# A change to a kernel

A Trainium2 kernel in Tile. Each change is traced through the code before it is run; then its result is given, and at the end why.

## The inputs

From the reference program:

~~~python
D_MODEL = 1024
BATCH = 1
SEQ = 1024
DEPTH = 1
DEC_BATCH = 1
DEC_SEQ = 32
PAST_LEN = 512
CHUNK = 64
N_META = 16
Q_BLOCK = 128
SB_HEADS = 8
SB_HEAD_DIM = 64
SB_WIDTH = SB_HEADS * SB_HEAD_DIM
HG_HEADS = 4
HG_HEAD_DIM = 128
HG_WIDTH = HG_HEADS * HG_HEAD_DIM
D_FF = 2816
EPS = 1e-6
IN_SPLITS = [SB_WIDTH, SB_WIDTH, SB_WIDTH, HG_WIDTH, HG_WIDTH, HG_WIDTH, HG_WIDTH, D_MODEL, D_MODEL]
N_IN = sum(IN_SPLITS)
kernel_name = 'streaming_stickbreak_hgrn2_macaron'
_drawn_inputs = setup_inputs
def setup_inputs(seed: int = 0) -> dict:
    key = jax.random.key(seed)
    ks = jax.random.split(key, 32)
    nrm = lambda k, s, sc: jax.random.normal(k, s, jnp.float32) * sc
    gain = lambda k, s: 1.0 + 0.02 * jax.random.normal(k, s, jnp.float32)
    L_cache = N_META + PAST_LEN
    return {
        'x_prompt': nrm(ks[0], (BATCH, SEQ, D_MODEL), 1.0),
        'x_sample': nrm(ks[1], (DEC_BATCH, DEC_SEQ, D_MODEL), 1.0),
        'cache_sb_k': nrm(ks[2], (DEPTH, DEC_BATCH, L_cache, SB_HEADS, SB_HEAD_DIM), 1.0),
        'cache_sb_v': nrm(ks[3], (DEPTH, DEC_BATCH, L_cache, SB_HEADS, SB_HEAD_DIM), 1.0),
        'state_hgrn': nrm(ks[4], (DEPTH, DEC_BATCH, HG_HEADS, HG_HEAD_DIM, HG_HEAD_DIM), 0.5),
        'meta_tokens': nrm(ks[5], (N_META, D_MODEL), 1.0),
        'ffn1_norm': gain(ks[6], (DEPTH, D_MODEL)),
        'ffn1_w_gate': nrm(ks[7], (DEPTH, D_MODEL, D_FF), D_MODEL ** -0.5),
        'ffn1_w_up': nrm(ks[8], (DEPTH, D_MODEL, D_FF), D_MODEL ** -0.5),
        'ffn1_w_down': nrm(ks[9], (DEPTH, D_FF, D_MODEL), D_FF ** -0.5),
        'mix_norm': gain(ks[10], (DEPTH, D_MODEL)),
        'w_in': nrm(ks[11], (DEPTH, D_MODEL, N_IN), D_MODEL ** -0.5),
        'b_gate': nrm(ks[12], (DEPTH, 2 * D_MODEL), 0.02),
        'hg_lb_logits': nrm(ks[13], (DEPTH + 1, HG_WIDTH), 0.1),
        'hg_out_norm': gain(ks[14], (DEPTH, HG_WIDTH)),
        'w_branch_a': nrm(ks[15], (DEPTH, SB_WIDTH, D_MODEL), SB_WIDTH ** -0.5),
        'w_branch_b': nrm(ks[16], (DEPTH, HG_WIDTH, D_MODEL), HG_WIDTH ** -0.5),
        'w_out': nrm(ks[17], (DEPTH, D_MODEL, D_MODEL), D_MODEL ** -0.5),
        'ffn2_norm': gain(ks[18], (DEPTH, D_MODEL)),
        'ffn2_w_gate': nrm(ks[19], (DEPTH, D_MODEL, D_FF), D_MODEL ** -0.5),
        'ffn2_w_up': nrm(ks[20], (DEPTH, D_MODEL, D_FF), D_MODEL ** -0.5),
        'ffn2_w_down': nrm(ks[21], (DEPTH, D_FF, D_MODEL), D_FF ** -0.5),
        'final_norm': gain(ks[22], (D_MODEL,)),
    }
def setup_inputs(seed=0):
    import zlib
    import numpy as np
    out = dict(_drawn_inputs(seed))
    spreads = {}
    factors = {'ffn1_norm': 5.47,
     'b_gate': 22.554,
     'hg_out_norm': 64.0,
     'ffn2_norm': 8.0,
     'final_norm': 7.965,
     'cache_sb_k': 8.0,
     'cache_sb_v': 6.738}
    for name, (base, spread) in spreads.items():
        noise = np.random.default_rng([zlib.crc32(name.encode()), seed]).standard_normal(out[name].shape)
        drawn = base * np.exp(spread * noise) if base else spread * noise
        out[name] = __import__('jax').numpy.asarray(drawn.astype(out[name].dtype))
    for name, factor in factors.items():
        out[name] = (out[name] * factor).astype(out[name].dtype)
    return out
~~~

## The kernel

This version passes the check below. Parts that the changes do not touch are left out, as marked.

~~~python
from contextlib import ExitStack
import numpy as np
import concourse.bass as bass
import concourse.tile as tile
from concourse import mybir
from concourse._compat import with_exitstack
F32 = mybir.dt.float32
F32R = mybir.dt.float32r
BF16 = mybir.dt.bfloat16
AF = mybir.ActivationFunctionType
ALU = mybir.AluOpType
AX = mybir.AxisListType
P = 128
D = 1024
KC = D // P
N_META = 16
SEQ = 1024
NS = 32
T = N_META + SEQ + NS
SAMP0 = N_META + SEQ
TT = ((0, 400), (400, 384), (784, 288))
TD = ((16, 384), (400, 384), (784, 288))
# ... lines 23 to 26 left out
HD = 64
HG = 4
L_CACHE = 528
EPS = 1e-6
NEG = -1.0e30
COL_QA, COL_KA, COL_VA, COL_ZF, COL_IH, COL_QH, COL_G, COL_GA, COL_GB = (
    0, 512, 1024, 1536, 2048, 2560, 3072, 3584, 4608)
BL = 32
GW = 384
LEVELS = (64, 32, 16, 8, 4, 2, 1)
NF = len(LEVELS) - 1
def _constants():
    ident = np.eye(P, dtype=np.float32)
# ... lines 40 to 42 left out
    sample = np.tile(causal[:NS, :NS], (4, 1))
    s = np.arange(BL)
    masks = []
    for L in LEVELS[2:]:
        same = (s[:, None] // (2 * L)) == (s[None, :] // (2 * L))
        left = (s[:, None] // L) % 2 == 0
        right = (s[None, :] // L) % 2 == 1
        masks.append((same & left & right).astype(np.float32))
    masks.append(np.eye(BL, dtype=np.float32))
    masks = np.tile(np.stack(masks, 1).reshape(BL, NF * BL), (4, 1))
    return np.ascontiguousarray(
        np.concatenate([ident, ones, causal, sample, masks], 1))
C_ID, C_ON, C_CA, C_SM, C_HG, C_END = 0, 128, 256, 384, 416, 416 + NF * BL
BANKS = {"mm": 2, "z": 4, "tr": 1, "o": 1}
def rev(ap):
    last = ap.ap[-1]
    return bass.AP(ap.tensor, ap.offset + (last[1] - 1) * last[0],
                   [list(x) for x in ap.ap[:-1]] + [[-last[0], last[1]]])
@with_exitstack
def tile_encoder_step(ctx, tc, x_prompt, x_sample, cache_k, cache_v, state_hgrn, meta_tokens,
                      ffn1_norm, ffn1_w_gate, ffn1_w_up, ffn1_w_down, mix_norm, w_in, b_gate,
                      hg_lb_logits, hg_out_norm, w_branch_a, w_branch_b, w_out,
# ... lines 65 to 71 stand in the diff
        load = A.preload_act_table_set(name).ins
        for i in table["used"]:
            tc.add_manual_dep(load, i.name, order, reason="table")
        table["set"], table["used"], table["name"] = load, [], name
    def act(out, in_, func, **more):
        i = A.activation(out, in_, func, **more).ins
        tc.add_manual_dep(i, table["set"].name, order, reason="table")
        table["used"].append(i)
    base = ctx.enter_context(tc.tile_pool(name="base", bufs=1))
    wp = ctx.enter_context(tc.tile_pool(name="wp", bufs=3))
    psum = ctx.enter_context(tc.tile_pool(name="psum", bufs=2, space=bass.MemoryType.PSUM))
    dram = ctx.enter_context(tc.tile_pool(name="dram", bufs=1, space=bass.MemoryType.DRAM))
    rot = [0]
    def bank(tag=None, rotate=False):
        if rotate:
            tag = ("mm", "z", "mm", "z", "tr", "z", "o", "z")[rot[0] % 8]
            rot[0] += 1
        return psum.tile([P, 512], F32, tag=tag, name=f"ps_{tag}", bufs=BANKS[tag])
    cst = base.tile([P, C_CA], F32, name="cst")
    nc.sync.dma_start(cst, const[:, :C_CA])
    cst2 = base.tile([P, C_END - C_CA], F32, name="cst2")
    ident = cst[:, C_ID:C_ID + P]
    causal = cst2[:, :P]
    smask = cst2[:, C_SM - C_CA:C_SM - C_CA + NS]
# ... lines 96 to 99 left out
    identb = base.tile([P, P], BF16, name="identb")
    causalb = base.tile([P, P], BF16, name="causalb")
    epsb = base.tile([P, 1], F32, name="epsb")
    V.memset(epsb, EPS)
    oneb = base.tile([P, 1], F32, name="oneb")
    V.memset(oneb, 1.0)
    functions("natural_log_exp_and_others")
    class Wide:
        def __init__(self, tag, dt):
            self.tiles = [base.tile([P, KC, n], dt, tag=f"{tag}{j}", name=f"{tag}{j}")
                          for j, (_, n) in enumerate(TT)]
# ... lines 111 to 117 left out
    def weights(parts, own=None):
        raw = wp.tile([P, D], F32, tag="raw", name="raw", bufs=2)
        n = 0
        for src, k in parts:
            m = src.shape[-1]
            dst = raw[:, n:n + k * m]
            if k > 1:
                nc.sync.dma_start(dst.rearrange("p (k m) -> p k m", k=k),
                                  src.rearrange("(k p) m -> p k m", p=P))
            else:
                nc.sync.dma_start(dst, src)
            n += k * m
        if own is None:
            hi = wp.tile([P, D], F32R, tag="whi", name="whi")
            lo = wp.tile([P, D], F32R, tag="wlo", name="wlo")
        else:
            hi, lo = own()
        A.activation(hi, raw, AF.Copy)
        V.tensor_tensor(lo, raw, hi.bitcast(F32), op=ALU.subtract)
        return hi, lo
    mark = [None]
    def products(ps, n, terms):
        last = len(terms) - 1
        for j, (wh, wl, xh, xl) in enumerate(terms):
            PE.matmul(ps[:, :n], wh, xh, start=(j == 0), stop=False)
            PE.matmul(ps[:, :n], wh, xl, start=False, stop=False)
            mark[0] = PE.matmul(ps[:, :n], wl, xh, start=False, stop=(j == last)).ins
    def ktile(w, k):
        return w[:, k * P:(k + 1) * P]
    def split(dst_h, dst_l, src):
        A.activation(dst_h, src, AF.Copy)
        V.tensor_tensor(dst_l, src, dst_h.bitcast(F32), op=ALU.subtract)
    width = [TW]
    def normalise(pool, srcs, xh, xl, j, R, t0, n):
# ... lines 152 to 158 left out
        for first, last, eng in ((0, 5, G), (5, KC, V)):
# ... lines 160 to 171 left out
        waiting.append(finish)
    waiting = []
    def finish_one():
        while waiting:
            waiting.pop(0)()
# ... lines 177 to 182 left out
        act(y, y, AF.Exp, scale=-0.5)
        G.tensor_tensor(ms, ms, y, op=ALU.mult)
        G.tensor_tensor(ms, ms, y, op=ALU.mult)
# ... lines 186 to 193 left out
    def ffn(pool, tiles, acc, xh, xl, R, w_gate, w_up, w_down, own, final, after, opening, later=None):
# ... lines 195 to 204 left out
            def gate(t0, n, tag=None):
                return dot(gh, gl, t0, n, tag)
# ... lines 207 to 250 left out
    xh, xl = big("xh", F32R), big("xl", F32R)
    R = base.tile([P, T], F32, tag="R", name="R")
    x1_dram = dram.tile([P, KC, T], F32, name="x1_dram")
    gate_dram = dram.tile([16, P, T], F32, name="gate_dram")
    with tc.tile_pool(name="f1", bufs=2) as pool:
        parts = [(meta_tokens, 0, N_META)]
# ... lines 257 to 261 left out
        def load(t0, n):
            loaded[t0] = []
            for src, c, r in parts:
                if t0 <= c < t0 + n:
                    tag = slots.pop(0)
                    xt = pool.tile([P, D], F32, tag=tag, name="xt", bufs=depth[tag])
                    nc.sync.dma_start(xt[:r], src)
                    loaded[t0].append((xt, c - t0, r))
# ... lines 270 to 325 left out
        def spread(r1, t0, n):
            ps = bank("z")
            diag = pool.tile([P, width[0]], F32, tag="tot", name="tot", bufs=2)
# ... lines 329 to 332 left out
        def own():
            hi = pool.tile([P, D], F32R, tag="dh", name="dh", bufs=2)
            lo = pool.tile([P, D], F32R, tag="dl", name="dl", bufs=2)
# ... lines 336 to 338 left out
        R1 = base.tile([P, T], F32, tag="R", name="R")
# ... lines 340 to 356 left out
        oab = big("acc", F32)
        xh, xl, R = xh1, xl1, R1
        def project(col, evac, tiles=TT):
            project_all([(col, evac)], tiles)
        def project_all(units, tiles=TT, rotate=False, between=None):
            ws = [weights([(w_in[0][:, col:col + P], KC)]) for col, _ in units]
            pending = []
            for t0, n in tiles:
                for (wh, wl), (_, evac) in zip(ws, units):
                    ps = bank("mm", rotate=rotate)
                    products(ps, n, [(ktile(wh, k), ktile(wl, k), xh[:, k, t0:t0 + n], xl[:, k, t0:t0 + n])
                                     for k in range(KC)])
                    if pending:
                        pending.pop()()
                    later = evac(ps, t0, n)
                    if later:
                        pending.append(later)
                if between:
                    between()
            if pending:
                pending.pop()()
        def zf_unit(h):
            def evac(ps, t0, n):
                z = oab[:, h, t0:t0 + n]
                V.tensor_tensor(z, ps[:, :n], R[:, t0:t0 + n], op=ALU.mult)
                act(z, z, AF.Sigmoid)
            return COL_ZF + h * P, evac
        project_all([zf_unit(h) for h in range(3)], TT, True, finish_one)
    def gate_units(pool, js):
        project_all([gate_spec(pool, j) for j in js], TD)
    def gate_unit(pool, j):
        gate_units(pool, [j])
    def gate_spec(pool, j):
        def evac(ps, t0, n):
            st = pool.tile([P, GW], F32, tag="gst", name="gst", bufs=2)
            V.tensor_tensor(st[:, :n], ps[:, :n], R[:, t0:t0 + n], op=ALU.mult)
            nc.sync.dma_start(gate_dram[j, :, t0:t0 + n], st[:, :n])
# ... lines 394 to 400 stand in the diff
                st = pool.tile([P, GW], F32, tag="gst", name="gst", bufs=2)
                sg = oab[:, 4 + h, t0:t0 + n]
                V.tensor_tensor(sg, ps[:, :n], R[:, t0:t0 + n], op=ALU.mult)
                act(st[:, :n], sg, AF.Sigmoid)
                V.scalar_tensor_tensor(sg, sg, hgn[:, h:h + 1], st[:, :n], op0=ALU.mult, op1=ALU.mult)
            return COL_G + h * P, evac
        project_all([zf_unit(3)], TT, True)
        for h in range(HG):
            project_all([g_unit(h)], TD, True)
        functions("natural_log_exp_and_others")
        lmax = base.tile([P, HG], F32, name="lmax")
        V.tensor_tensor(lmax, lg[:, 0, :], lg[:, 1, :], op=ALU.max)
        for l in range(2):
            V.tensor_tensor(lg[:, l, :], lg[:, l, :], lmax, op=ALU.subtract)
        act(lg, lg, AF.Exp)
        lsum = base.tile([P, HG], F32, name="lsum")
        V.tensor_tensor(lsum, lg[:, 0, :], lg[:, 1, :], op=ALU.add)
        V.reciprocal(lsum, lsum)
        for l in range(2):
            V.tensor_tensor(lg[:, l, :], lg[:, l, :], lsum, op=ALU.mult)
        lb = base.tile([P, HG], F32, name="lb")
        V.tensor_tensor(lb, lg[:, 0, :], lg[:, 1, :], op=ALU.add)
        V.tensor_tensor(lb, lb, lg[:, 0, :], op=ALU.subtract)
        omlb = base.tile([P, HG], F32, name="omlb")
        V.tensor_scalar(omlb, lb, -1.0, 1.0, op0=ALU.mult, op1=ALU.add)
# ... lines 426 to 429 left out
        def head_units(h):
            qs, ivs, ims = heads.setdefault(h, ([], [], []))
# ... lines 432 to 436 left out
            def evac_i(ps, t0, n):
                ih = pool.tile([P, TW], F32, tag="ih", name="ih", bufs=2)
                V.tensor_tensor(ih[:, :n], ps[:, :n], R[:, t0:t0 + n], op=ALU.mult)
                def rows():
                    pt = bank("tr")
                    iv = pool.tile([P, GW], F32, tag="iv", name="iv", bufs=4)
                    r0, npr = (N_META if t0 == 0 else 0), (n // P)
# ... lines 444 to 456 left out
        def decays(f, kg, q, r0, wr, wf):
# ... lines 458 to 460 left out
            def pairs(a, o=0):
# ... lines 462 to 499 left out
            def halves(a, o=0):
                return a[:, o:o + wf].rearrange("p (n h l) -> p n h l", h=2, l=L)
# ... lines 502 to 523 left out
        for h in range(HG):
            qs, ivs, ims = heads.pop(h)
            S = None
            for g, (t0, n) in enumerate(TT):
# ... lines 528 to 542 left out
                kt = pool.tile([P, 4 * P], F32, tag="kt", name="kt", bufs=2)
# ... lines 544 to 551 left out
                def scores(pp, c, blocks):
                    for l in range(NF):
                        for i in range(blocks):
                            x = c + i * BL
                            fine = l < NF - 1
                            left = ms[l + 2][:, x:x + BL] if fine else kg[:, r0 + x:r0 + x + BL]
                            right = ms[l + 2][:, x:x + BL] if fine else q[:, x:x + BL]
                            PE.matmul(pp[i * BL:(i + 1) * BL, (l + 3) * BL:(l + 4) * BL], left, right,
                                      start=True, stop=True)
                    rows = blocks * BL
                    pm = pool.tile([P, NF * BL], F32, tag="pm", name="pm", bufs=2)
                    V.tensor_tensor(pm[:rows], pp[:rows, 3 * BL:(NF + 3) * BL], hmask[:rows], op=ALU.mult)
                    sd = pool.tile([P, BL], F32, tag="sd", name="sd", bufs=2)
                    V.tensor_reduce(sd[:rows], pm[:rows].rearrange("p (l t) -> p t l", l=NF), axis=AX.X, op=ALU.add)
                    return sd
                def chunk(j):
# ... lines 568 to 579 left out
                    for i in range(4):
                        rows = slice(i * BL, (i + 1) * BL)
                        (G if i < 2 else V).tensor_copy(sc[rows, rows], sd[rows])
                    return sc
                ready = [chunk(0), chunk(1)]
# ... lines 585 to 595 left out
                po = bank("o" if g % 2 == 0 else "z")
# ... lines 597 to 607 left out
                if g == 2:
# ... lines 609 to 614 left out
                    PE.matmul(po[:, c:c + NS], Sin, qe[:, c:c + NS], start=False, stop=True)
                    new = state()
                    V.scalar_tensor_tensor(new, Sin, total[1], pU[:, 3 * P:], op0=ALU.mult, op1=ALU.add)
                    nc.sync.dma_start(o_shg[0, 0, h], new)
                    nc.sync.dma_start(o_phg[0, 0, h], S)
                if fill[3 * h + g] == 2:
                    gate_unit(pool, units.pop(0))
                sq = pool.tile([P, GW], F32, tag="gst", name="sq", bufs=2)
                A.activation(sq[:, :wr], po[:, :wr], AF.Square)
                pn = bank("z")
                PE.matmul(pn[:, :wr], ones, sq[:, :wr], start=True, stop=True)
                xs = pool.tile([P, GW], F32, tag="xs", name="xs")
                y = pool.tile([P, GW], F32, tag="y", name="y")
                V.tensor_scalar(xs[:, :wr], pn[:, :wr], 1.0 / P, EPS, op0=ALU.mult, op1=ALU.add)
                act(y[:, :wr], xs[:, :wr], AF.Ln)
                act(y[:, :wr], y[:, :wr], AF.Exp, scale=-0.5)
                G.tensor_tensor(xs[:, :wr], xs[:, :wr], y[:, :wr], op=ALU.mult)
                G.tensor_tensor(xs[:, :wr], xs[:, :wr], y[:, :wr], op=ALU.mult)
                V.tensor_scalar(xs[:, :wr], xs[:, :wr], -0.5, 1.5, op0=ALU.mult, op1=ALU.add)
                G.tensor_tensor(y[:, :wr], y[:, :wr], xs[:, :wr], op=ALU.mult)
                V.tensor_tensor(y[:, :wr], y[:, :wr], po[:, :wr], op=ALU.mult)
                ob = oab[:, 4 + h, t0 + r0:t0 + n]
                G.tensor_tensor(ob, ob, y[:, :wr], op=ALU.mult)
                if fill[3 * h + g]:
# ... lines 639 to 840 stand in the diff
                        for j in range(4):
# ... lines 842 to 849 stand in the diff
            split(oh[:, k, t0:t0 + n], ol[:, k, t0:t0 + n], oab[:, k, t0:t0 + n])
    width[0] = GW
    with tc.tile_pool(name="f2", bufs=2) as pool:
        acc = big("acc", F32)
        for t0, n in TD:
            nc.sync.dma_start(acc[:, :, t0:t0 + n], x1_dram[:, :, t0:t0 + n])
        def merge(m):
            wh, wl = weights([(w_branch_a[0][:, m * P:(m + 1) * P], 4), (w_branch_b[0][:, m * P:(m + 1) * P], 4)])
            mh = pool.tile([P, T], F32R, tag="mh", name="mh", bufs=4)
            ml = pool.tile([P, T], F32R, tag="ml", name="ml", bufs=4)
            ga = pool.tile([P, T], F32, tag="ga", name="ga")
            gb = pool.tile([P, T], F32, tag="gb", name="gb")
            for j, g in ((m, ga), (8 + m, gb)):
                nc.sync.dma_start(g[:, N_META:], gate_dram[j, :, N_META:])
                act(g[:, N_META:], g[:, N_META:], AF.Sigmoid, bias=bg[:, j:j + 1])
            for t0, n in TD:
                s = slice(t0, t0 + n)
                for k0, g in ((0, ga), (4, gb)):
                    ps = bank(rotate=True)
                    products(ps, n, [(ktile(wh, k), ktile(wl, k), oh[:, k, s], ol[:, k, s])
                                     for k in range(k0, k0 + 4)])
                    V.tensor_tensor(g[:, s], ps[:, :n], g[:, s], op=ALU.mult)
                G.tensor_tensor(ga[:, s], ga[:, s], gb[:, s], op=ALU.add)
                split(mh[:, s], ml[:, s], ga[:, s])
            return mh, ml
        xh2, xl2 = big("xh", F32R), big("xl", F32R)
        R2 = base.tile([P, T], F32, tag="R", name="R")
# ... lines 877 to 884 left out
        def out_block(cs, mids, last):
            ws = [weights([(w_out[0][c * P:(c + 1) * P, :], 1)]) for c in cs]
            def one(m, t0, n):
# ... lines 888 to 910 left out
        ready = [0]
        def after2(t0, n):
            while ready[0] < 9:
# ... lines 914 to 928 left out
                rs = pool.tile([P, 1], F32, tag="rs", name="rs")
# ... lines 930 to 940 left out
        def opening(gate, up, finish):
# ... lines 942 to 944 left out
            with tc.issue_after(mark[0]):
                waiting.pop(0)()
# ... lines 947 to 964 left out
    arrays, args = {}, []
# ... lines 966 to 975 left out
~~~

## The check

Each version is built for the chip and then run in the instruction-level simulator with its race detector on. The run must end, and the outputs must be finite and agree with the reference within bounds. A version can fail by a data race, a semaphore race, a deadlock, NaN or inf, wrong values, a read of memory that it has not written, or a refusal by the build. The simulator fills memory that was never written with NaN and refuses most reads of bytes that still belong to an earlier tile. Tile gives a tile its slot at its first write; tiles of one tag take their slots in the order in which the code first writes them, while other ready work may be reordered; a deadlock over slots is found when the kernel is built.

## Change 1, to the kernel above

~~~diff
--- before.py
+++ after.py
@@ -65,7 +65,20 @@
                       ffn2_norm, ffn2_w_gate, ffn2_w_up, ffn2_w_down, final_norm, const,
                       y_prompt, y_sample, o_pk, o_pv, o_phg, o_sk, o_sv, o_shg):
     nc = tc.nc
-    V, A, G, PE = nc.vector, nc.scalar, nc.gpsimd, nc.tensor
+    V, A, G = nc.vector, nc.scalar, nc.gpsimd
+    class InOrder:
+        on, last = False, None
+        def queue(self, made):
+            if self.on:
+                if self.last is not None:
+                    tc.add_manual_dep(made.ins, self.last.name, order, reason="order")
+                self.last = made.ins
+            return made
+        def matmul(self, *args, **more):
+            return self.queue(nc.tensor.matmul(*args, **more))
+        def transpose(self, *args, **more):
+            return self.queue(nc.tensor.transpose(*args, **more))
+    PE = InOrder()
     table = {"set": None, "used": []}
     order = mybir.DependencyInfo(mybir.DependencyClass.NoSync, mybir.DependencyReason.DATA)
     def functions(name):
@@ -394,7 +407,6 @@
         return COL_GA + j * P, evac
     units = list(range(16))
     fill = (1, 1, 1, 1, 1, 1, 1, 1, 1, 1, 1, 0)
-    between = (0, 0, 1, 2)
     with tc.tile_pool(name="hg", bufs=1) as pool:
         def g_unit(h):
             def evac(ps, t0, n):
@@ -639,202 +651,203 @@
                     gate_unit(pool, units.pop(0))
     V.tensor_copy(identb, ident)
     V.tensor_copy(causalb, causal)
+    functions("sigmoid_and_others")
     with tc.tile_pool(name="at", bufs=1) as pool:
-        pairs, samp = {}, {}
-        def raw(p, col, c, tiles=TT):
-            f = pool.tile([P, T], F32, tag="raw", name="raw", bufs=3)
-            def evac(ps, t0, n):
-                V.scalar_tensor_tensor(f[:, t0:t0 + n], ps[:, :n], c, R[:, t0:t0 + n],
-                                       op0=ALU.mult, op1=ALU.mult)
-            project_all([(col + p * P, evac)], tiles, p == 0)
-            return f
+        ends = pool.tile([P, 2 * NS], F32, name="ends")
+        G.memset(ends, 0.0)
         def keep(f):
             t = pool.tile([P, NS], F32, tag="keep", name="keep", bufs=8)
             A.activation(t, f[:, SAMP0:SAMP0 + NS], AF.Copy)
             return t
-        def pair_q(p):
-            f = raw(p, COL_QA, HD ** -0.5, TD)
-            pairs[p] = [f]
-            samp[p] = [keep(f)]
-        def pair_k(p):
-            f = raw(p, COL_KA, 1.0)
-            pairs[p].append(f)
-            samp[p].append(keep(f))
-        def pair_v(p):
-            f = raw(p, COL_VA, 1.0)
-            vt = pool.tile([P, 9, P], F32, tag="vt", name="vt", bufs=2)
-            vs = pool.tile([NS, P], F32, tag="vs", name="vs", bufs=4)
-            rows_out(p, pairs[p][1], o_pk, o_sk, None, None)
-            rows_out(p, f, o_pv, o_sv, vt, vs)
-            pairs[p].append(vt)
-            samp[p].append(vs)
-        def halves(f, spans, name):
-            hi = pool.tile([P, SAMP0], F32R, tag=name + "h", name=name + "h")
-            lo = pool.tile([P, SAMP0], F32R, tag=name + "l", name=name + "l")
-            return [(hi, lo, f, a, b) for a, b in spans]
-        def rows_out(p, src, dp, ds, vt, vs):
-            hs = slice(2 * p, 2 * p + 2)
-            for g in range(2):
-                ps = bank("tr" if p else "z")
-                for j in range(4):
-                    c = N_META + g * 512 + j * P
-                    PE.transpose(ps[:, j * P:(j + 1) * P], src[:, c:c + P], ident)
-                if vt is not None:
-                    dst = vt[:, 4 * g:4 * g + 4, :]
+        def fine(p):
+            out = []
+            for f, name in zip(raws[p], "qk"):
+                out.append([pool.tile([P, SEQ], F32R, tag=name + x, name=name + x) for x in "hl"])
+            for a, b in ((0, 400), (400, 784), (784, SEQ)):
+                for f, (hi, lo) in zip(raws[p], out):
+                    split(hi[:, a:b], lo[:, a:b], f[:, a:b])
+            return out
+        def weigh(parts, n, carry):
+            rows = parts[-1][0].stop
+            left = pool.tile([P, 513], F32, tag="left", name="left", bufs=4)
+            at = pool.tile([P, 512], F32, tag="aa", name="aa", bufs=4)
+            st = left[:, 512 - n:512]
+            for r, z in parts:
+                act(st[r], z, AF.Sigmoid, scale=-1.0)
+                act(at[r, :n], z, AF.Sigmoid)
+            if carry is None:
+                G.memset(left[:rows, 512:], 1.0)
+            else:
+                G.tensor_copy(left[:rows, 512:], carry[:rows])
+            one = oneb[:rows, 0:1].to_broadcast([rows, n])
+            V.tensor_tensor_scan(rev(st[:rows]), rev(st[:rows]), one,
+                                 1.0 if carry is None else carry[:rows], op0=ALU.mult, op1=ALU.mult)
+            V.tensor_tensor(at[:rows, :n], at[:rows, :n], left[:rows, 513 - n:], op=ALU.mult)
+            return at, left[:, 512 - n:513 - n]
+        def flip(at, rows, cols, tag="tr"):
+            ps = bank(tag)
+            for j, (c, w) in enumerate(cols):
+                PE.transpose(ps[:w, j * rows:(j + 1) * rows], at[:rows, c:c + w], ident[:rows, :rows])
+            out = pool.tile([P, 512], F32, tag="aT", name="aT", bufs=2)
+            for w in sorted({w for _, w in cols}):
+                of = [j for j, c in enumerate(cols) if c[1] == w]
+                x, y = of[0] * rows, (of[-1] + 1) * rows
+                if w == P:
+                    A.activation(out[:, x:y], ps[:, x:y], AF.Copy)
                 else:
-                    dst = pool.tile([P, 4, P], F32, tag="kt", name="kt", bufs=1)
-                A.activation(dst, ps.rearrange("p (j c) -> p j c", c=P), AF.Copy)
-                r0 = N_META + g * 512
+                    V.tensor_copy(out[:w, x:y], ps[:w, x:y])
+            return out
+        raws, values_of, hilo, samp = {}, {}, {}, {}
+        class Whole:
+            def __init__(self, p, i, k0, k1, carry, group):
+                self.p, self.i, self.k0, self.k1, self.carry, self.group = p, i, k0, k1, carry, group
+                self.n = k1 - k0
+                self.diag = k1 == P * (i + 1)
+                self.cols = [(c, P) for c in range(0, self.n, P)]
+            def scores(self):
+                p, w = self.p, self.n
+                if p not in hilo:
+                    hilo[p] = fine(p)
+                (qh, ql), (kh, kl) = hilo[p]
+                zps = [bank("z"), bank("z")]
+                qc, kc = slice(self.i * P, (self.i + 1) * P), slice(self.k0, self.k1)
+                for j, (a, b) in enumerate(((qh, kh), (qh, kl), (ql, kh))):
+                    for e in range(2):
+                        rs = slice(e * HD, (e + 1) * HD)
+                        PE.matmul(zps[e][:, :w], a[rs, qc], b[rs, kc], start=(j == 0),
+                                  stop=(j == 2 and not self.diag))
+                if self.diag:
+                    for e in range(2):
+                        PE.matmul(zps[e][:, w - P:w], identb, causalb, start=False, stop=True)
+                self.at = []
                 for e in range(2):
-                    nc.sync.dma_start(
-                        dp[0, 0, r0:r0 + 512, 2 * p + e, :].rearrange("(j r) c -> r j c", r=P),
-                        dst[:, :, e * HD:(e + 1) * HD])
-            ps = bank("tr" if p else "z")
-            PE.transpose(ps[:N_META, :P], src[:, 0:N_META], ident)
-            PE.transpose(ps[:NS, P:2 * P], src[:, SAMP0:SAMP0 + NS], ident)
-            if vt is not None:
-                dm, dsm = vt[:N_META, 8, :], vs
-            else:
-                dm = pool.tile([N_META, P], F32, tag="km", name="km")
-                dsm = pool.tile([NS, P], F32, tag="ks", name="ks")
-            V.tensor_copy(dm, ps[:N_META, :P])
-            V.tensor_copy(dsm, ps[:NS, P:2 * P])
-            nc.sync.dma_start(dp[0, 0, 0:N_META, hs, :].rearrange("r h c -> r (h c)"), dm)
-            nc.sync.dma_start(ds[0, 0, :, hs, :].rearrange("r h c -> r (h c)"), dsm)
-        pair_q(0)
-        pair_k(0)
-        pair_v(0)
-        for p in range(4):
-            qf, kf, vt = pairs.pop(p)
-            qsp = halves(qf, ((16, 400), (400, 784), (784, 1040)), "q")
-            ksp = halves(kf, ((0, 400), (400, 784), (784, 1040)), "k")
-            for parts in zip(qsp, ksp):
-                for hi, lo, f, a, b in parts:
-                    split(hi[:, a:b], lo[:, a:b], f[:, a:b])
-            (qh, ql), (kh, kl) = qsp[0][:2], ksp[0][:2]
-            def weigh(zp, rows, n, carry):
-                zz = zp[:rows, :n]
-                ab = pool.tile([P, 512], F32, tag="ab", name="ab", bufs=2)
-                A.activation(ab[:rows, :n], zz, AF.Abs)
-                act(ab[:rows, :n], ab[:rows, :n], AF.Exp, scale=-1.0)
-                act(ab[:rows, :n], ab[:rows, :n], AF.Ln, bias=oneb[:rows])
-                V.scalar_tensor_tensor(ab[:rows, :n], zz, 0.0, ab[:rows, :n], op0=ALU.max, op1=ALU.add)
-                sm = pool.tile([P, 512], F32, tag="sm", name="sm", bufs=3)
-                one = oneb[:rows, 0:1].to_broadcast([rows, n])
-                V.tensor_tensor_scan(rev(sm[:rows, :n]), one, rev(ab[:rows, :n]),
-                                     0.0 if carry is None else carry[:rows, 0:1], op0=ALU.mult, op1=ALU.add)
-                at = pool.tile([P, 512], F32, tag="aa", name="aa", bufs=2)
-                V.tensor_tensor(at[:rows, :n], zz, sm[:rows, :n], op=ALU.subtract)
-                act(at[:rows, :n], at[:rows, :n], AF.Exp)
-                return at, sm
-            def flip(at, rows, cols):
-                ps = bank("tr")
-                for j, (c, w) in enumerate(cols):
-                    PE.transpose(ps[:w, j * P:j * P + rows], at[:rows, c:c + w], ident[:rows, :rows])
-                out = pool.tile([P, 512], F32, tag="aT", name="aT", bufs=2)
-                full = [j for j, (c, w) in enumerate(cols) if w == P]
-                part = [j for j, (c, w) in enumerate(cols) if w < P]
-                if full:
-                    lo, hi = min(full), max(full) + 1
-                    if rows == P:
-                        V.tensor_copy(out[:, lo * P:hi * P], ps[:, lo * P:hi * P])
-                    else:
-                        for j in full:
-                            V.tensor_copy(out[:, j * P:j * P + rows], ps[:, j * P:j * P + rows])
-                for j in part:
-                    w = cols[j][1]
-                    V.tensor_copy(out[:w, j * P:j * P + rows], ps[:w, j * P:j * P + rows])
-                return out
-            for i in range(8):
-                n = N_META + P * (i + 1)
-                if i < 3:
-                    pieces = [(0, n)]
-                elif i < 7:
-                    pieces = [(400, n), (0, 400)]
-                else:
-                    pieces = [(656, n), (400, 656), (0, 400)]
-                if i % 4 == 0:
-                    po = bank("o")
-                oc = (i % 4) * P
-                carry = [None, None]
-                for k0, k1 in pieces:
-                    w = k1 - k0
-                    cols = [] if k0 else [(0, N_META)]
-                    cols += [(c, P) for c in range(0 if k0 else N_META, w, P)]
-                    zps = [bank("z"), bank("z")]
-                    diag = k1 == n
-                    qc, kc = slice(N_META + i * P, N_META + (i + 1) * P), slice(k0, k1)
-                    for j, (a, b) in enumerate(((qh, kh), (qh, kl), (ql, kh))):
-                        for e in range(2):
-                            rs = slice(e * HD, (e + 1) * HD)
-                            PE.matmul(zps[e][:, :w], a[rs, qc], b[rs, kc], start=(j == 0),
-                                      stop=(j == 2 and not diag))
-                    if diag:
-                        for e in range(2):
-                            PE.matmul(zps[e][:, w - P:w], identb, causalb, start=False, stop=True)
-                    aTs = []
+                    at, self.carry[e] = weigh([(slice(0, P), zps[e][:, :w])], w, self.carry[e])
+                    self.at.append(at)
+            def flips(self):
+                self.aT = [flip(at, P, self.cols, tag) for at, tag in zip(self.at, ("tr", "z"))]
+            def values(self):
+                if "po" not in self.group:
+                    self.group["po"] = bank("o")
+                po, oc, i, p = self.group["po"], (self.i % 4) * P, self.i, self.p
+                vt = values_of[p]
+                for j, (c, _) in enumerate(self.cols):
                     for e in range(2):
-                        at, carry[e] = weigh(zps[e], P, w, carry[e])
-                        aTs.append(flip(at, P, cols))
-                    for j, (c, kw) in enumerate(cols):
-                        vi = 8 if kw < P else (k0 + c - N_META) // P
-                        for e in range(2):
-                            rs = slice(e * HD, (e + 1) * HD)
-                            PE.matmul(po[rs, oc:oc + P], vt[:kw, vi, rs], aTs[e][:kw, j * P:(j + 1) * P],
-                                      start=(k1 == n and j == 0), stop=(k0 == 0 and j == len(cols) - 1))
-                if p < 3 and i in (2, 4, 6):
-                    (pair_q, pair_k, pair_v)[i // 2 - 1](p + 1)
-                if i % 4 == 3:
-                    q0, cut = N_META + (i - 3) * P, 384 if i == 3 else 256
+                        rs = slice(e * HD, (e + 1) * HD)
+                        PE.matmul(po[rs, oc:oc + P], vt[:, (self.k0 + c) // P, rs],
+                                  self.aT[e][:, j * P:(j + 1) * P],
+                                  start=(self.diag and j == 0), stop=(self.k0 == 0 and j == len(self.cols) - 1))
+                if i % 4 == 3 and self.k0 == 0:
+                    q0, cut = (i - 3) * P, 400 if i == 3 else 272
                     A.activation(oab[:, p, q0:q0 + cut], po[:, :cut], AF.Copy)
                     A.activation(oab[:, p, q0 + cut:q0 + 512], po[:, cut:], AF.Copy)
-            for _ in range(between[p]):
-                gate_unit(pool, units.pop(0))
-        for p in range(4):
-            hs = slice(2 * p, 2 * p + 2)
-            qs, ks, vs = samp[p]
-            kc = pool.tile([P, 5, P], F32, tag="raw", name="kc", bufs=3)
-            vc = pool.tile([P, 5, P], F32, tag="vt", name="vc", bufs=2)
-            for dst, src in ((kc, cache_k), (vc, cache_v)):
+        class Ends:
+            rows = slice(0, 2 * NS)
+            def __init__(self, p, k0, k1, carry, group):
+                self.p, self.k0, self.k1, self.carry, self.group = p, k0, k1, carry, group
+                self.n = k1 - k0
+                self.cols = [(c, min(P, self.n)) for c in range(0, self.n, P)]
+            def scores(self):
+                qf, kf = raws[self.p]
+                rows, n = self.rows, self.n
+                if self.k1 == SAMP0:
+                    for e in range(2):
+                        rs = slice(e * HD, (e + 1) * HD)
+                        A.activation(ends[rs, e * NS:(e + 1) * NS], qf[rs, SAMP0 - NS:SAMP0], AF.Copy)
+                zp = bank("z")
+                PE.matmul(zp[rows, :n], ends, kf[:, self.k0:self.k1], start=True, stop=True)
+                z = zp[rows, :n]
+                if n < P:
+                    z = pool.tile([2 * NS, N_META], F32, tag="zend", name="zend")
+                    V.tensor_tensor(z, zp[rows, :n], smask[rows, N_META:], op=ALU.add)
+                self.at, self.carry[0] = weigh([(rows, z)], n, self.carry[0])
+            def flips(self):
+                self.aT = flip(self.at, 2 * NS, self.cols)
+            def values(self):
+                if "po" not in self.group:
+                    self.group["po"] = bank("o")
+                po, vt = self.group["po"], values_of[self.p]
+                for j, (c, w) in enumerate(self.cols):
+                    for e in range(2):
+                        rs = slice(e * HD, (e + 1) * HD)
+                        x = j * 2 * NS + e * NS
+                        PE.matmul(po[rs, :NS], vt[:w, (self.k0 + c) // P, rs], self.aT[:w, x:x + NS],
+                                  start=(self.k1 == SAMP0), stop=(self.k0 == 0 and j == len(self.cols) - 1))
+                if self.k0 == 0:
+                    A.activation(oab[:, self.p, SEQ:SAMP0], po[:, N_META:NS], AF.Copy)
+        class Cached:
+            n = 256
+            def __init__(self, p, both):
+                self.p, self.both = p, both
+            def scores(self):
+                p = self.p
+                kc = pool.tile([P, 5, P], F32, tag="raw", name="kc", bufs=3)
+                self.load(kc, cache_k)
+                self.kcT = pool.tile([P, L_CACHE], F32, tag=("qh", "ql", "kh", "kl")[p], name="kcT")
+                ps = bank("tr")
+                for j in range(4):
+                    PE.transpose(ps[:, j * P:(j + 1) * P], kc[:, j, :], ident)
+                A.activation(self.kcT[:, 0:512], ps, AF.Copy)
+                ps = bank("z")
+                PE.transpose(ps[:, :N_META], kc[:N_META, 4, :], ident[:N_META, :N_META])
+                V.tensor_copy(self.kcT[:, 512:528], ps[:, :N_META])
+                if p < 2:
+                    self.vc()
+            def load(self, dst, src):
+                p = self.p
                 for e in range(2):
                     nc.sync.dma_start(dst[:, 0:4, e * HD:(e + 1) * HD],
                                       src[0, 0, 0:512, 2 * p + e, :].rearrange("(j r) c -> r j c", r=P))
-                nc.sync.dma_start(dst[0:N_META, 4, :], src[0, 0, 512:528, hs, :].rearrange("r h c -> r (h c)"))
-            kcT = pool.tile([P, L_CACHE], F32, tag="qh", name="kcT")
-            ps = bank("tr")
-            for j in range(4):
-                PE.transpose(ps[:, j * P:(j + 1) * P], kc[:, j, :], ident)
-            A.activation(kcT[:, 0:512], ps, AF.Copy)
-            ps = bank("z")
-            PE.transpose(ps[:, :N_META], kc[:N_META, 4, :], ident[:N_META, :N_META])
-            V.tensor_copy(kcT[:, 512:528], ps[:, :N_META])
-            if p % 2 == 0:
-                zs = pool.tile([P, 560], F32, tag="kt", name="zs")
-            for e in range(2):
-                rs = slice(e * HD, (e + 1) * HD)
-                r0 = 64 * (p % 2) + 32 * e
-                zp = bank("z")
-                PE.matmul(zp[r0:r0 + 32, :512], qs[rs], kcT[rs, 0:512], start=True, stop=True)
-                V.tensor_copy(zs[r0:r0 + 32, 0:512], zp[r0:r0 + 32, :512])
-                zp = bank("z")
-                PE.matmul(zp[r0:r0 + 32, :N_META], qs[rs], kcT[rs, 512:528], start=True, stop=True)
-                PE.matmul(zp[r0:r0 + 32, N_META:N_META + NS], qs[rs], ks[rs], start=True, stop=True)
-                V.tensor_copy(zs[r0:r0 + 32, 512:528], zp[r0:r0 + 32, :N_META])
-                V.tensor_tensor(zs[r0:r0 + 32, 528:560], zp[r0:r0 + 32, N_META:N_META + NS],
-                                smask[r0:r0 + 32, :], op=ALU.add)
-            samp[p] = (vc, vs)
-            if p % 2 == 1:
+                nc.sync.dma_start(dst[0:N_META, 4, :],
+                                  src[0, 0, 512:528, 2 * p:2 * p + 2, :].rearrange("r h c -> r (h c)"))
+            def vc(self):
+                tag, n = ("vt", 2) if self.p < 2 else ("raw", 3)
+                t = pool.tile([P, 5, P], F32, tag=tag, name="vc", bufs=n)
+                self.load(t, cache_v)
+                self.both["vc"].append(t)
+            def flips(self):
+                p, both = self.p, self.both
+                qs, ks, vs = samp[p]
+                if p % 2 == 0:
+                    both["zs"] = pool.tile([P, 560], F32, tag="kt", name="zs")
+                zs = both["zs"]
+                both["vs"].append(vs)
+                for e in range(2):
+                    rs = slice(e * HD, (e + 1) * HD)
+                    r0 = 64 * (p % 2) + 32 * e
+                    zp, ze = bank("z"), bank("z")
+                    PE.matmul(zp[r0:r0 + 32, :512], qs[rs], self.kcT[rs, 0:512], start=True, stop=True)
+                    PE.matmul(ze[r0:r0 + 32, :N_META], qs[rs], self.kcT[rs, 512:528], start=True, stop=True)
+                    PE.matmul(ze[r0:r0 + 32, N_META:N_META + NS], qs[rs], ks[rs], start=True, stop=True)
+                    V.tensor_copy(zs[r0:r0 + 32, 512:528], ze[r0:r0 + 32, :N_META])
+                    V.tensor_tensor(zs[r0:r0 + 32, 528:560], ze[r0:r0 + 32, N_META:N_META + NS],
+                                    smask[r0:r0 + 32, :], op=ALU.add)
+                    V.tensor_copy(zs[r0:r0 + 32, 0:512], zp[r0:r0 + 32, :512])
+                if p % 2 == 1:
+                    a1, carry = weigh([(slice(0, P), zs[:, 512:560])], 48, None)
+                    a0, _ = weigh([(slice(0, P), zs[:, 0:512])], 512, carry)
+                    both["at"] = a1, a0
+            def values(self):
+                if self.p >= 2:
+                    self.vc()
+        class Sample:
+            n = 256
+            def __init__(self, p, both):
+                self.p, self.both = p, both
+            def scores(self):
+                pass
+            def flips(self):
+                a1, a0 = self.both["at"]
+                self.T = (flip(a1, P, [(0, N_META), (N_META, NS)]),
+                          flip(a0, P, [(c, P) for c in range(0, 512, P)], "z"))
+            def values(self):
                 po = bank("o")
-                a1, carry = weigh(zs[:, 512:560], P, 48, None)
-                T1 = flip(a1, P, [(0, N_META), (N_META, NS)])
-                a0, _ = weigh(zs[:, 0:512], P, 512, carry)
-                T0 = flip(a0, P, [(c, P) for c in range(0, 512, P)])
-                for pp_ in (p - 1, p):
-                    vc_, vs_ = samp.pop(pp_)
+                T1, T0 = self.T
+                for x in range(2):
+                    pp_, vc_, vs_ = self.p + x, self.both["vc"][x], self.both["vs"][x]
+                    oc = x * NS
                     for e in range(2):
                         rs = slice(e * HD, (e + 1) * HD)
-                        r0 = 64 * (pp_ % 2) + 32 * e
-                        oc = (pp_ % 2) * NS
+                        r0 = 64 * x + 32 * e
                         out = po[rs, oc:oc + NS]
                         PE.matmul(out, vs_[:, rs], T1[:NS, P + r0:P + r0 + 32], start=True, stop=False)
                         PE.matmul(out, vc_[:N_META, 4, rs], T1[:N_META, r0:r0 + 32], start=False, stop=False)
@@ -842,8 +855,126 @@
                             PE.matmul(out, vc_[:, j, rs], T0[:, j * P + r0:j * P + r0 + 32],
                                       start=False, stop=(j == 3))
                     V.tensor_copy(oab[:, pp_, SAMP0:SAMP0 + NS], po[:, oc:oc + NS])
-        gate_units(pool, units)
-    functions("sigmoid_and_others")
+        def projected(p, name):
+            f = pool.tile([P, T], F32, tag="raw", name="raw", bufs=3)
+            col, c = {"q": (COL_QA, HD ** -0.5), "k": (COL_KA, 1.0), "v": (COL_VA, 1.0)}[name]
+            def evac(ps, t0, n):
+                V.scalar_tensor_tensor(f[:, t0:t0 + n], ps[:, :n], c, R[:, t0:t0 + n],
+                                       op0=ALU.mult, op1=ALU.mult)
+            def done():
+                if name == "k":
+                    raws[p], samp[p] = [None, f], [None, keep(f)]
+                    return rows_out(p, f, o_pk, o_sk, None, None)
+                if name == "q":
+                    raws[p][0], samp[p][0] = f, keep(f)
+                    return []
+                vt = pool.tile([P, 9, P], F32, tag="vt", name="vt", bufs=2)
+                vs = pool.tile([NS, P], F32, tag="vs", name="vs", bufs=4)
+                values_of[p] = vt
+                samp[p].append(vs)
+                return rows_out(p, f, o_pv, o_sv, vt, vs)
+            return col + p * P, evac, TT, done
+        def gate(j):
+            return gate_spec(pool, j) + (TD, lambda: [])
+        def rows_out(p, src, dp, ds, vt, vs):
+            hs = slice(2 * p, 2 * p + 2)
+            kt = [None]
+            def block(g):
+                ps = bank("mm")
+                for j in range(4):
+                    c = g * 512 + j * P
+                    PE.transpose(ps[:, j * P:(j + 1) * P], src[:, c:c + P], ident)
+                if vt is not None:
+                    dst = vt[:, 4 * g:4 * g + 4, :]
+                else:
+                    dst = pool.tile([P, 4, P], F32, tag="kt", name="kt", bufs=1)
+                A.activation(dst, ps.rearrange("p (j c) -> p j c", c=P), AF.Copy)
+                r0 = g * 512
+                for e in range(2):
+                    nc.sync.dma_start(
+                        dp[0, 0, r0:r0 + 512, 2 * p + e, :].rearrange("(j r) c -> r j c", r=P),
+                        dst[:, :, e * HD:(e + 1) * HD])
+            def ends_():
+                ps = bank("mm")
+                PE.transpose(ps[:N_META, :P], src[:, SEQ:SAMP0], ident)
+                PE.transpose(ps[:NS, P:2 * P], src[:, SAMP0:SAMP0 + NS], ident)
+                if vt is not None:
+                    dm, dsm = vt[:N_META, 8, :], vs
+                else:
+                    dm = pool.tile([N_META, P], F32, tag="km", name="km")
+                    dsm = pool.tile([NS, P], F32, tag="ks", name="ks")
+                V.tensor_copy(dm, ps[:N_META, :P])
+                V.tensor_copy(dsm, ps[:NS, P:2 * P])
+                nc.sync.dma_start(dp[0, 0, SEQ:SAMP0, hs, :].rearrange("r h c -> r (h c)"), dm)
+                nc.sync.dma_start(ds[0, 0, :, hs, :].rearrange("r h c -> r (h c)"), dsm)
+            return [lambda: block(0), lambda: block(1), ends_]
+        def stream(makers):
+            specs = {}
+            def ready(j):
+                if j < len(makers) and j not in specs:
+                    spec = makers[j]()
+                    specs[j] = spec, weights([(w_in[0][:, spec[0]:spec[0] + P], KC)])
+            ready(0)
+            for j in range(len(makers)):
+                (_, evac, tiles, done), (wh, wl) = specs.pop(j)
+                for x, (t0, n) in enumerate(tiles):
+                    ps = bank("mm")
+                    products(ps, n, [(ktile(wh, k), ktile(wl, k), xh[:, k, t0:t0 + n], xl[:, k, t0:t0 + n])
+                                     for k in range(KC)])
+                    evac(ps, t0, n)
+                    if x == 0:
+                        ready(j + 1)
+                    yield done() if x == len(tiles) - 1 else []
+        def pair_units(p):
+            return [lambda name=name: projected(p, name) for name in "kqv"]
+        def run_chunk(source, late):
+            for work in next(source):
+                late.append(work)
+        pieces = []
+        for p in range(4):
+            carry, group = [None], {}
+            pieces += [Ends(p, k0, k1, carry, group) for k0, k1 in ((SEQ, SAMP0), (512, SEQ), (0, 512))]
+            for i in range(8):
+                if i % 4 == 0:
+                    group = {}
+                carry, n = [None, None], P * (i + 1)
+                pieces += [Whole(p, i, k0, k1, carry, group) for k0, k1 in ([(0, n)] if i < 4 else [(512, n), (0, 512)])]
+        both = [{"vc": [], "vs": []} for _ in range(2)]
+        pieces += [Cached(p, both[p // 2]) for p in range(4)] + [Sample(2 * x, both[x]) for x in range(2)]
+        late = []
+        first = stream(pair_units(0))
+        for _ in range(9):
+            run_chunk(first, late)
+        todo = [9, 9, 9, 3 * (len(units) - 1), 3]
+        fill = stream([u for p in range(1, 4) for u in pair_units(p)] + [lambda j=j: gate(j) for j in units])
+        PE.on = True
+        while late:
+            late.pop(0)()
+        stages = [[x for x in pieces if getattr(x, "p", 0) == p and isinstance(x, (Whole, Ends))] for p in range(4)]
+        stages.append(pieces[-6:])
+        share = {}
+        for count, stage in zip(todo, stages):
+            total, acc_, given = sum(x.n for x in stage), 0, 0
+            for x in stage:
+                acc_ += x.n
+                upto = (count * acc_ + total // 2) // total if x is not stage[-1] else count
+                share[id(x)] = upto - given
+                given = upto
+        AHEAD = 2
+        for x in pieces[:AHEAD]:
+            x.scores()
+        for s in range(len(pieces) + 1):
+            if s:
+                pieces[s - 1].values()
+            if s < len(pieces):
+                pieces[s].flips()
+                if s + AHEAD < len(pieces):
+                    pieces[s + AHEAD].scores()
+                if late:
+                    late.pop(0)()
+                for _ in range(share[id(pieces[s])]):
+                    run_chunk(fill, late)
+        PE.on = False
     oh, ol = big("xh", F32R), big("xl", F32R)
     for t0, n in TD:
         for k in range(KC):
~~~

### Trace

1. Inventory, in diff order.
- Hunk 1: `PE` becomes `InOrder`, which adds an edge from each matmul or transpose to the previous one while `on` is true.
- Hunk 2: `between` goes.
- Hunk 3: `functions("sigmoid_and_others")` moves ahead of the "at" pool. The pair code becomes `fine`, `weigh`, `flip` and the classes `Whole`, `Ends`, `Cached`, `Sample`. New tags are `left` (4 slots), `ends` and `zend`; `aa` has 4 slots; `ab` and `sm` go. Q blocks now start at column 0.
- Hunk 4: `projected`, `rows_out`, `stream` and a loop over `pieces` that interleaves projection chunks and the `late` list. `gate_units(pool, units)` and the old `functions` call go.

2. `InOrder`: `tc.add_manual_dep(made.ins, self.last.name, order, ...)` has the argument form of `act`, so the newer instruction follows the older. `order` is assigned before the first call, and `mark[0] = PE.matmul(...).ins` still gets an object with `.ins`. No defect here.

3. `weigh` arithmetic. `st` is `left[:, 512-n:512]`, and column 512 holds the carry or 1. The reversed scan gives inclusive products of sigmoid(-z). `left[rows, 513-n:]` is shifted by one, so position c gets the product over later keys. The returned `left[:, 512-n:513-n]` is the whole product. This equals exp(z - sm) of the removed code. A masked -1e30 gives sigmoid 0 and complement 1, both finite. Only Sigmoid goes through `act` here, under the set loaded before it.

4. Geometry. `Whole` i=0 covers queries 0..127 and keys 0..127; i=3 covers keys 0..511; i=7 has (512,1024) then (0,512). The causal mask lands on `w-P:w` only if `k1 == P*(i+1)`. `Ends` takes queries 1008..1039; with keys 1024..1039 the slice `smask[rows, N_META:]` has columns 16..31, which match. Queries 1008..1023 are dropped by `po[:, N_META:NS]`. `ends` is zeroed and only its diagonal halves are rewritten, so the 128-deep contraction keeps the heads apart.

5. Accumulation in "o". `start` is true once per (block, e), and the e halves lie in partitions 0..63 and 64..127, hence different quadrants. The Trainium skill's PSUM page says the first matmul's clear covers bank × written quadrants; block i-1 is complete by then, so nothing open is cleared.

6. Chunk counts. Eleven gates were taken in "hg", so 5 units remain. `todo` is 9+9+9+12+3 = 42, and the stream has 9·3 + 5·3 = 42 chunks. The generator is never exhausted.

7. Does forced PE order deadlock over slots? `aa`: step s flips piece s before `scores` of s+2, so four slots hold two pieces. `left`: the carry is read by the next piece, before the fourth later tile. `aT`: `values(s-1)` precedes `flips(s)`. "tr", "z" and "mm" tiles are drained where they are made. Tag `raw`: k1 is first written at step 1, after `scores` of piece 3 has run `fine(0)` at that step. `vc` of p=1 waits for vt3, whose last read is `values(59)` in step 60, after the loads in program order; no PE instruction needs that `vc` until `Sample`. No cycle shows in the printed lines.

8. Space: `left` 8320 + `aa` 8192 replaces `ab` 4096 + `sm` 6144 + `aa` 4096, about 2 KiB growth. The total cannot be formed, because tiles are left out.

9. When is each part of `vt` written relative to its readers? For pair 0, nine chunks run and then `while late: late.pop(0)()` drains everything, so all of vt0 is written first. For pair 1 the work is spread. Stage 0 has 15 pieces (indices 0..14) with n = 16, 512, 512, 128, 256, 384, 512, 128, 512, 256, 512, 384, 512, 512, 512, total 5648. At index 10, acc = 3728 and (9·3728+2824)//5648 = 6. So k and q of pair 1 are done before `scores(15)` in step 13.

10. At index 13, acc = 5136 and (46224+2824)//5648 = 8. The last piece, index 14, therefore gets the ninth chunk. That chunk is the last tile of v1, and only its `done()` makes vt1 and returns `[lambda: block(0), lambda: block(1), ends_]`. In step 14 the `late` pop stands before `run_chunk`, so none of v1's `late` items is issued in step 14.

11. The k1 items in `late`: k1's three came at its third chunk, (9a+2824)//5648 = 3, a ≥ 1569, index 5. One item is popped per step, so they leave at steps 6, 7 and 8, and the list is empty by step 14. The v1 items thus go out as `block(0)` in step 15, `block(1)` in step 16 and `ends_` in step 17, each after that step's `values` and `flips`.

12. Readers: step 16 begins with `pieces[15].values()`. Piece 15 is `Ends(1, SEQ, SAMP0, ...)`, the first of its pair. It issues `PE.matmul(po[rs, :NS], vt[:w, (self.k0 + c) // P, rs], ...)` with k0 = 1024, c = 0, w = 16, which is `vt[:16, 8, rs]`. The only writer of that block is `V.tensor_copy(dm, ps[:N_META, :P])` in `ends_`, with `dm = vt[:N_META, 8, :]`. It is traced at step 17, after the read.

13. Could scheduling save it? Dependencies follow the traced order: the read at step 16 comes first, and the step 17 copy becomes a write after a read, held behind it. `InOrder` also puts the `ends_` transposes after that matmul. So no schedule fills the block in time.

14. What lies in those bytes? `block(0)` in step 15 writes only `vt[:, 0:4, :]`, and `block(1)` would write 4..7. vt1 is the second tile of a tag with two slots, so vt0's block 8 sits in the other slot. The bytes are fresh NaN or leftovers from an earlier pool's tile; either way this tile has not written them. Pieces 16 and 17 read blocks 4..7 at step 17 and 0..3 at step 18, after their writes, so only block 8 is early. Pairs 2 and 3 repeat the pattern at steps 31 and 46.

15. Remaining: `Cached` reads of `samp[p]` for q, k and `vs` come after every pair is done, and `Sample` indices T1 `P + r0` match `flip` with rows = 128. Nothing earlier appears.

16. Forecast: the fault of steps 10 to 14 is certain on every schedule. A matmul reads 16 rows of `vt` block 8 for pair 1 before any instruction has written them. NaN or wrong values in the output would be the consequence, but the unwritten read is met first. A build refusal over space cannot be excluded but has no printed support.

Verdict before the run: it reads memory that it has not written, or goes out of bounds (chance of passing: 4 in 100).

### Result

The version read memory that it had not written, or went out of bounds.

~~~text
RuntimeError: Attempt to read data for sbuf tensor vt_13001 (id: 1041) accessed memory that's potentially conflicting with
  - f_11605 (line 546, id: 880)
~~~

## Trying a fix

Steps 9 to 14 found this. `vt_13001` is the `vt` tile read before `ends_` fills block 8; its bytes still carry `f_11605` (line 546, id: 880), likely an earlier pool's tile. Ids 1041 and 880 name the two tiles. Writes must precede the reads in `values`.

~~~diff
--- before.py
+++ after.py
@@ -908,5 +908,5 @@
                 nc.sync.dma_start(dp[0, 0, SEQ:SAMP0, hs, :].rearrange("r h c -> r (h c)"), dm)
                 nc.sync.dma_start(ds[0, 0, :, hs, :].rearrange("r h c -> r (h c)"), dsm)
-            return [lambda: block(0), lambda: block(1), ends_]
+            return [ends_, lambda: block(1), lambda: block(0)]
         def stream(makers):
             specs = {}
~~~

For pair 1, `ends_`, `block(1)` and `block(0)` now go out in steps 15, 16 and 17. The pieces of `Ends` read block 8, blocks 4..7 and blocks 0..3 in steps 16, 17 and 18, so each write comes one step earlier. Pairs 2 and 3 have the same spacing. No tile or slot is added. A later numerical or ordering fault that this stop hid remains the main risk. Chance of passing: 84 in 100.

The patched version passed the check.

The pass confirms that the order of the three `late` items was the fault and shows no second one behind it; the patched version was not run on a chip. The patch cures the fault and keeps the interleaving. The K items are reordered too, which their readers did not need. The margin is one step per block; draining `late` before the next pair's first `values` would be another place, untested.

## Why change 1 failed

The deciding rule is that the bytes of a tile that a matmul reads must be written through that tile, in traced order, before the read; it comes from the message and the order of the code. Before the change `pair_v` called `rows_out`, which wrote all nine blocks of `vt` at once, and the pair's loop came later.

A chip would be harmed: the code makes the matmul multiply by leftover bytes where the 16 V rows should be. Not run on a chip.

The trace in hindsight. Steps 10 to 12 decided it, and they hold: the last chunk of v1, one late item per step, and the read one step ahead of its write. The recount gives the same total of 5648, 8 chunks by piece 13 and 42 in all. The result settles the doubt of step 14: the bytes belonged to another tile and were not fresh. It also settles step 16's doubt about space, since the build went through. Step 8 could not form its total because of left-out tiles. The pass of the patched version bears out step 15, where nothing else appeared.

To carry over. When a change hands work to a queue drained one item per step, list for every part of a tile the step in which its write leaves the queue and the step of the first read of that part, above all where one stage ends and the next begins. Parts that are read later may be written later: in the patched version `block(0)` goes out in step 17, after the first matmul read of the tile in step 16.
